# A change to a kernel

A Trainium2 kernel in Tile. Each change is traced through the code before it is run; then its result is given, and at the end why.

## The inputs

From the reference program:

~~~python
D_MODEL = 2048
BATCH = 1
SEQ = 256
DEPTH = 1
MEM_LEN = 256
MLA_HEADS = 8
Q_LORA = 512
KV_LORA = 512
QK_NOPE = 128
QK_ROPE = 64
V_HEAD = 128
ROPE_THETA = 10000.0
MLA_OUT = MLA_HEADS * V_HEAD
CONV_WIDTH = 1024
CONV_K = 3
X_HEADS = 4
X_HEAD_DIM = 256
X_WIDTH = X_HEADS * X_HEAD_DIM
D_FF = 5632
FFN_CONV_K = 3
N_BRANCH = 3
Q_BLOCK = 128
EPS = 1e-6
SPLITS = (Q_LORA, KV_LORA, QK_ROPE, CONV_WIDTH, CONV_WIDTH, CONV_WIDTH, X_WIDTH, N_BRANCH * D_MODEL)
IN_COLS = Q_LORA + KV_LORA + QK_ROPE + 3 * CONV_WIDTH + X_WIDTH + N_BRANCH * D_MODEL
kernel_name = "hybrid_mla_shortconv_memxattn_convffn_encoder"
_drawn_inputs = setup_inputs
def setup_inputs(seed: int = 0) -> dict:
    key = jax.random.key(seed)
    ks = jax.random.split(key, 24)
    L = DEPTH
    f32 = jnp.float32
    def nrm(k, shape, scale):
        return jax.random.normal(k, shape, f32) * scale
    def gain(k, shape):
        return 1.0 + 0.01 * jax.random.normal(k, shape, f32)
    return {
        "x": nrm(ks[0], (BATCH, SEQ, D_MODEL), 1.0),
        "mem": nrm(ks[1], (BATCH, MEM_LEN, D_MODEL), 1.0),
        "positions": jnp.broadcast_to(jnp.arange(SEQ, dtype=jnp.int32), (BATCH, SEQ)),
        "mix_norm": gain(ks[2], (L, D_MODEL)),
        "w_in": nrm(ks[3], (L, D_MODEL, IN_COLS), D_MODEL ** -0.5),
        "q_norm": gain(ks[4], (L, Q_LORA)),
        "w_uq": nrm(ks[5], (L, Q_LORA, MLA_HEADS * (QK_NOPE + QK_ROPE)), Q_LORA ** -0.5),
        "kv_norm": gain(ks[6], (L, KV_LORA)),
        "w_ukv": nrm(ks[7], (L, KV_LORA, MLA_HEADS * (QK_NOPE + V_HEAD)), KV_LORA ** -0.5),
        "w_o_mla": nrm(ks[8], (L, MLA_OUT, D_MODEL), MLA_OUT ** -0.5),
        "conv_w": nrm(ks[9], (L, CONV_K, CONV_WIDTH), CONV_K ** -0.5),
        "w_out_conv": nrm(ks[10], (L, CONV_WIDTH, D_MODEL), CONV_WIDTH ** -0.5),
        "mem_norm": gain(ks[11], (L, D_MODEL)),
        "w_mem_kv": nrm(ks[12], (L, D_MODEL, 2 * X_WIDTH), D_MODEL ** -0.5),
        "w_o_mem": nrm(ks[13], (L, X_WIDTH, D_MODEL), X_WIDTH ** -0.5),
        "gate_bias": nrm(ks[14], (L, N_BRANCH * D_MODEL), 0.01),
        "w_o": nrm(ks[15], (L, D_MODEL, D_MODEL), D_MODEL ** -0.5),
        "ffn_norm": gain(ks[16], (L, D_MODEL)),
        "w_up": nrm(ks[17], (L, D_MODEL, 2 * D_FF), D_MODEL ** -0.5),
        "ffn_conv_w": nrm(ks[18], (L, FFN_CONV_K, 2 * D_FF), FFN_CONV_K ** -0.5),
        "w_down": nrm(ks[19], (L, D_FF, D_MODEL), D_FF ** -0.5),
        "final_norm": gain(ks[20], (D_MODEL,)),
    }
def setup_inputs(seed=0):
    import zlib
    import numpy as np
    out = dict(_drawn_inputs(seed))
    spreads = {}
    factors = {'mix_norm': 5.858,
     'q_norm': 64.0,
     'kv_norm': 64.0,
     'mem_norm': 64.0,
     'gate_bias': 33.803,
     'ffn_norm': 64.0,
     'final_norm': 32.94}
    for name, (base, spread) in spreads.items():
        noise = np.random.default_rng([zlib.crc32(name.encode()), seed]).standard_normal(out[name].shape)
        drawn = base * np.exp(spread * noise) if base else spread * noise
        out[name] = __import__('jax').numpy.asarray(drawn.astype(out[name].dtype))
    for name, factor in factors.items():
        out[name] = (out[name] * factor).astype(out[name].dtype)
    return out
~~~

## The kernel

This version passes the check below.

~~~python
import math
from contextlib import ExitStack
import numpy as np
import concourse.bass as bass
import concourse.tile as tile
from concourse import mybir
from concourse._compat import with_exitstack
from concourse.masks import make_identity
F32 = mybir.dt.float32
F32R = mybir.dt.float32r
I32 = mybir.dt.int32
AF = mybir.ActivationFunctionType
ALU = mybir.AluOpType
AX = mybir.AxisListType
PSUM = bass.MemoryType.PSUM
P = 128
D = 2048
T = 256
KC = D // P
QL = 512
HEADS = 8
NOPE = 128
ROPE = 64
VD = 128
CW = 1024
XH = 4
XD = 256
FF = 5632
NFF = FF // P
NG = 2
GF = NFF // NG
EPS = 1e-6
WB = 2048
COLS = {}
_n = 0
for _name, _w in (
    ("mix", KC), ("mem", KC), ("qn", 4), ("kvn", 4), ("ffn", KC), ("fin", KC),
    ("gb", 3 * KC), ("cw", 3 * 8), ("invf", 1), ("sign", 1),
):
    COLS[_name] = _n
    _n += _w
NCOLS = _n
def _parts(c, bits, n):
    out = []
    for _ in range(n - 1):
        m, e = math.frexp(c)
        part = math.ldexp(round(math.ldexp(m, bits)), e - bits)
        out.append(part)
        c -= part
    out.append(c)
    return [float(np.float32(x)) for x in out]
TWO_PI = 2.0 * math.pi
STEP = 4096.0
COARSE = _parts(TWO_PI * STEP, 7, 5)
FINE = _parts(TWO_PI, 11, 4)
MAGIC = 12582912.0
PI_IN = 3.1415925
@with_exitstack
def tile_kernel(ctx: ExitStack, tc: tile.TileContext, a, out):
    nc = tc.nc
    ctx.enter_context(nc.allow_low_precision(reason="float32r halves hold float32 exactly"))
    const = ctx.enter_context(tc.tile_pool(name="const", bufs=1))
    raws = ctx.enter_context(tc.tile_pool(name="raws", bufs=3))
    his = ctx.enter_context(tc.tile_pool(name="his", bufs=3))
    los = ctx.enter_context(tc.tile_pool(name="los", bufs=2))
    slots = ctx.enter_context(tc.tile_pool(name="slots", bufs=55))
    tmp = ctx.enter_context(tc.tile_pool(name="tmp", bufs=2))
    tiny = ctx.enter_context(tc.tile_pool(name="tiny", bufs=2))
    mmps = ctx.enter_context(tc.tile_pool(name="mmps", bufs=5, space=PSUM))
    atps = ctx.enter_context(tc.tile_pool(name="atps", bufs=3, space=PSUM))
    def f32(ap):
        return ap.bitcast(F32)
    def slot(name, dtype=F32):
        return slots.tile([P, 2 * T], dtype, tag="slot", name=name)
    def half(t, i):
        return t[:, i * T : (i + 1) * T]
    def temp(name):
        tag, bufs = {"hl": ("hl", 2), "t": ("t", 3), "s": ("s", 2), "sq": ("sq", 3)}.get(name, ("w", 8))
        return tmp.tile([P, T], F32, tag=tag, name=name, bufs=bufs)
    cols = const.tile([P, NCOLS], F32, name="cols")
    nc.scalar.dma_start(cols, a["cols"])
    taps = const.tile([P, 6 * NFF], F32, name="taps")
    def col(name, i=0):
        if name == "fcw":
            return taps[:, i : i + 1]
        c = COLS[name] + i
        return cols[:, c : c + 1]
    ident = const.tile([P, P], F32, name="ident")
    make_identity(nc, ident)
    ones = const.tile([P, P], F32, name="ones")
    nc.gpsimd.memset(ones, 1.0)
    mhalf = const.tile([P, 2], F32, name="mhalf")
    nc.gpsimd.memset(mhalf, -0.5)
    def load(src, n=WB, pieces=1):
        raw = raws.tile([P, WB], F32, tag="raw", name="raw")
        w = n // pieces
        for i in range(pieces):
            s = slice(i * w, (i + 1) * w)
            nc.sync.dma_start(raw[:, s], src[:, s])
            yield raw
    def halves(raw, n=WB, pieces=1):
        hi = his.tile([P, WB], F32R, tag="hi", name="hi")
        lo = los.tile([P, WB], F32R, tag="lo", name="lo")
        w = n // pieces
        for i in range(pieces):
            s = slice(i * w, (i + 1) * w)
            nc.scalar.activation(hi[:, s], raw[:, s], AF.Copy)
            nc.vector.tensor_tensor(lo[:, s], raw[:, s], f32(hi[:, s]), op=ALU.subtract)
        return hi, lo
    def block(src, n=WB):
        return halves(next(load(src, n)), n)
    def psum(pool=mmps, tag="mm"):
        return pool.tile([P, 2 * T], F32, tag=tag, name="ps")
    def mm(hi, lo, off, xs):
        ps = psum()
        acc(ps, hi, lo, off, xs, True, True)
        return ps
    def acc(ps, hi, lo, off, xs, first, final):
        n = len(xs)
        for k, x in enumerate(xs):
            s = slice(off + k * P, off + (k + 1) * P)
            start, stop = first and k == 0, final and k == n - 1
            if stop:
                nc.tensor.matmul(ps[:, 0:T], lo[:, s], x[:, 0:T], start=False, stop=False)
                nc.tensor.matmul(ps, hi[:, s], x, start=start, stop=True)
            else:
                nc.tensor.matmul(ps, hi[:, s], x, start=start, stop=False)
                nc.tensor.matmul(ps[:, 0:T], lo[:, s], x[:, 0:T], start=False, stop=False)
    def acc1(ps, hi, lo, off, xs, first, final):
        p1 = ps[:, 0:T]
        n = len(xs)
        for k, x in enumerate(xs):
            s = slice(off + k * P, off + (k + 1) * P)
            start, stop = first and k == 0, final and k == n - 1
            nc.tensor.matmul(p1, hi[:, s], x[:, 0:T], start=start, stop=False)
            nc.tensor.matmul(p1, lo[:, s], x[:, 0:T], start=False, stop=False)
            nc.tensor.matmul(p1, hi[:, s], x[:, T:], start=False, stop=stop)
    def mm1(hi, lo, off, xs):
        ps = psum()
        acc1(ps, hi, lo, off, xs, True, True)
        return ps[:, 0:T]
    def total(ps):
        hl = temp("hl")
        nc.scalar.activation(hl, ps[:, T:], AF.Copy)
        t = temp("t")
        nc.vector.tensor_tensor(t, ps[:, 0:T], hl, op=ALU.add)
        return t
    def split(dst, src, gain=None):
        w = dst.shape[1] // 2
        if gain is None:
            nc.scalar.activation(dst[:, 0:w], src, AF.Copy)
            nc.vector.tensor_tensor(dst[:, w:], src, f32(dst[:, 0:w]), op=ALU.subtract)
        else:
            nc.scalar.activation(dst[:, 0:w], src, AF.Copy, scale=gain)
            nc.vector.scalar_tensor_tensor(
                dst[:, w:], src, gain, f32(dst[:, 0:w]), op0=ALU.mult, op1=ALU.subtract
            )
    def scaled(p1, by, name, gain=None):
        t = temp("t")
        nc.vector.tensor_tensor(t, p1, by, op=ALU.mult)
        d = slot(name, F32R)
        split(d, t, gain)
        return d
    def square_sum(sq, t, first):
        if first:
            nc.scalar.activation(sq, t, AF.Square)
        else:
            s = temp("s")
            nc.scalar.activation(s, t, AF.Square)
            nc.vector.tensor_tensor(sq, sq, s, op=ALU.add)
    def feature_sums(sq):
        ps = atps.tile([P, 2 * T], F32, tag="at", name="psm")
        for h in range(2):
            nc.tensor.matmul(
                ps[:, h : h + 1], sq[:, h * P : (h + 1) * P], ones[:, 0:1], start=True, stop=True
            )
        return ps[:, 0:2]
    def rsqrt(e, name):
        r = const.tile([P, 2], F32, name=name + "r")
        nc.gpsimd.tensor_tensor(r, e, mhalf, op=ALU.pow)
        return r
    def norm_factor(sq, n, name):
        e = tiny.tile([P, 2], F32, tag=name + "e", name=name + "e")
        nc.vector.tensor_scalar(e, feature_sums(sq), 1.0 / n, EPS, op0=ALU.mult, op1=ALU.add)
        return rsqrt(e, name)
    def spread(r, dst=None):
        ps = atps.tile([P, 2 * T], F32, tag="at", name="pss")
        for h in range(2):
            dg = tmp.tile([P, P], F32, tag="dg", name="dg")
            nc.vector.tensor_scalar(dg, ident, r[:, h : h + 1], None, op0=ALU.mult)
            nc.tensor.matmul(ps[:, h * P : (h + 1) * P], ones, dg, start=True, stop=True)
        if dst is None:
            return ps[:, 0:T]
        nc.scalar.activation(dst, ps[:, 0:T], AF.Copy)
        return dst
    class Tokens:
        def __init__(self, src, gain, name):
            self.src, self.gain, self.name = src, gain, name
            self.raw, self.xs = [], []
        def load(self, n):
            i = len(self.raw)
            t = self.raw[-1][0] if i % 2 else slots.tile([P, 2 * T], F32, tag="raw", name="xr", bufs=4)
            o = (i % 2) * T
            nc.sync.dma_start(t[:, o : o + n * T], self.src[:, i * T : (i + n) * T])
            self.raw += [(t, (i + j) % 2) for j in range(n)]
        def split(self, i):
            d = slot(f"{self.name}{i}", F32R)
            split(d, half(*self.raw[i]), col(self.gain, i))
            self.xs.append(d)
        def squares(self):
            sq = temp("sq")
            for i in range(KC):
                square_sum(sq, half(*self.raw[i]), i == 0)
            return sq
    win = iter(range(a["win"].shape[0]))
    def wblock():
        return block(a["win"][next(win)])
    tok = Tokens(a["xT"], "mix", "h")
    xs = tok.xs
    wl = [load(a["wq"][b], pieces=4) for b in range(3)]
    for i in range(4):
        tok.load(1)
        raw = next(wl[0])
        wl[0] = wl[0] if i < 3 else raw
    for b in range(1, 3):
        for i in range(4):
            if i % 2 == 0:
                tok.load(2)
            raw = next(wl[b])
        wl[b] = raw
    for i in range(2):
        tok.load(2)
    first = [psum(atps, "at") for _ in range(2)] + [psum() for _ in range(2)]
    for b in range(4):
        raw = wl[b] if b < 3 else next(load(a["wq"][b]))
        hi, lo = halves(raw, pieces=4)
        for k in range(4 * b, 4 * b + 4):
            tok.split(k)
            for i in range(4):
                acc1(first[i], hi, lo, (4 * (k % 4) + i) * P, [xs[k]], k == 0, k == KC - 1)
    nc.scalar.dma_start(taps, a["taps"])
    rs = norm_factor(tok.squares(), D, "x")
    rsb = spread(rs, const.tile([P, T], F32, name="rsb"))
    rs2 = const.tile([P, 2], F32, name="rs2")
    nc.vector.tensor_tensor(rs2, rs, rs, op=ALU.mult)
    rs2b = const.tile([P, T], F32, name="rs2b")
    nc.vector.tensor_tensor(rs2b, rsb, rsb, op=ALU.mult)
    mem = Tokens(a["memT"], "mem", "m")
    ms = mem.xs
    qx = []
    for i in range(8):
        if i < 4:
            ps = first[i][:, 0:T]
        else:
            ps = mm1(*wblock(), 0, xs)
        qx.append(scaled(ps, rsb, f"qx{i}", XD**-0.5))
        if i >= 4:
            for _ in range(2):
                mem.load(2)
            for k in range(4 * (i - 4), 4 * (i - 3)):
                mem.split(k)
    kx = []
    pend = []
    mb = slot("mb")
    for i in range(8):
        pend.append(mm1(*block(a["wmk"][i]), 0, ms))
        if i == 1:
            rm = norm_factor(mem.squares(), D, "m")
            spread(rm, half(mb, 0))
        if i >= 1:
            for ps in pend:
                kx.append(scaled(ps, half(mb, 0), f"kx{len(kx)}"))
            pend = []
    def values(src, n, nblk, xs, name):
        ps = [psum() for _ in range(2)]
        for b in range(nblk):
            hi, lo = block(src[n * nblk + b])
            for k in range(4):
                x = xs[b * 4 + k]
                s = slice(k * 512, (k + 1) * 512)
                start, stop = b + k == 0, b == nblk - 1 and k == 3
                for h in range(2):
                    xh = x[:, h * P : (h + 1) * P]
                    xl = x[:, T + h * P : T + (h + 1) * P]
                    nc.tensor.matmul(ps[h], xh, hi[:, s], start=start, stop=False)
                    nc.tensor.matmul(ps[h], xh, lo[:, s], start=False, stop=False)
                    nc.tensor.matmul(ps[h], xl, hi[:, s], start=False, stop=stop)
        vs = []
        for h in range(2):
            vh, vl = slot(f"{name}h{n}{h}", F32R), slot(f"{name}l{n}{h}", F32R)
            nc.scalar.activation(vh, ps[h], AF.Copy)
            nc.vector.tensor_tensor(vl, ps[h], f32(vh), op=ALU.subtract)
            vs.append((vh, vl))
        return vs
    vx = [values(a["wmv"], n, 4, ms, "vx") for n in range(2)]
    pos = half(slot("pos", I32), 0)
    nc.scalar.dma_start(pos, a["pos"])
    ang = temp("ang")
    nc.vector.tensor_copy(ang, pos)
    nc.vector.tensor_scalar(ang, ang, col("invf"), None, op0=ALU.mult)
    for unit, parts in ((TWO_PI * STEP, COARSE), (TWO_PI, FINE)):
        n = temp("n")
        nc.vector.tensor_scalar(n, ang, 1.0 / unit, MAGIC, op0=ALU.mult, op1=ALU.add)
        nc.vector.tensor_scalar(n, n, MAGIC, None, op0=ALU.subtract)
        for c in parts:
            nc.vector.scalar_tensor_tensor(ang, n, -c, ang, op0=ALU.mult, op1=ALU.add)
    nc.vector.tensor_scalar(ang, ang, PI_IN, -PI_IN, op0=ALU.min, op1=ALU.max)
    rot = slot("rot")
    cos, sin = half(rot, 0), half(rot, 1)
    neg = temp("neg")
    nc.vector.tensor_scalar(neg, ang, -1.0, None, op0=ALU.mult)
    nc.vector.tensor_tensor(neg, neg, ang, op=ALU.max)
    nc.vector.tensor_scalar(neg, neg, -1.0, math.pi / 2, op0=ALU.mult, op1=ALU.add)
    nc.scalar.activation(sin, ang, AF.Sin)
    nc.scalar.activation(cos, neg, AF.Sin)
    nc.vector.tensor_scalar(sin, sin, col("sign"), None, op0=ALU.mult)
    def rope(x, w):
        sw = slot("sw")
        for q in range(4):
            o = q ^ 1
            nc.scalar.dma_start(
                sw[q * 32 : (q + 1) * 32, 0 : w * T], x[o * 32 : (o + 1) * 32, 0 : w * T]
            )
        for i in range(w):
            nc.vector.tensor_tensor(half(x, i), half(x, i), cos, op=ALU.mult)
            nc.vector.tensor_tensor(half(sw, i), half(sw, i), sin, op=ALU.mult)
            nc.vector.tensor_tensor(half(x, i), half(x, i), half(sw, i), op=ALU.add)
    def attend(terms, row, vslices, name, res):
        ps = atps.tile([P, 2 * T], F32, tag="at", name="pss")
        for h in range(2):
            for i, (q, k, r) in enumerate(terms):
                qh, ql = q[r, h * P : (h + 1) * P], q[r, T + h * P : T + (h + 1) * P]
                kh, kl = k[r, 0:T], k[r, T:]
                nc.tensor.matmul(half(ps, h), qh, kh, start=i == 0, stop=False)
                nc.tensor.matmul(half(ps, h), ql, kh, start=False, stop=False)
                nc.tensor.matmul(half(ps, h), qh, kl, start=False, stop=i == len(terms) - 1)
        nm = tiny.tile([P, 2], F32, tag="nm", name="nm")
        nc.vector.tensor_reduce(
            nm, ps.rearrange("p (h k) -> p h k", h=2), axis=AX.X, op=ALU.max, negate=True
        )
        sm = tiny.tile([P, 2], F32, tag="sm", name="sm")
        p = slot("p")
        for h in range(2):
            nc.scalar.activation(
                half(p, h), half(ps, h), AF.Exp, bias=nm[:, h : h + 1], accum_out=sm[:, h : h + 1]
            )
        rc = tiny.tile([P, 2], F32, tag="rc", name="rc")
        nc.vector.reciprocal(rc, sm)
        for h in range(2):
            nc.vector.scalar_tensor_tensor(
                half(p, h), half(p, h), rc[:, h : h + 1], row, op0=ALU.mult, op1=ALU.mult
            )
        yield
        pst = atps.tile([P, 2 * T], F32, tag="at", name="pst")
        for c in range(2):
            for h in range(2):
                o = c * T + h * P
                nc.tensor.transpose(
                    pst[:, o : o + P], p[:, h * T + c * P : h * T + (c + 1) * P], ident
                )
        ph, pl = slot("ph", F32R), slot("pl", F32R)
        nc.scalar.activation(ph, pst, AF.Copy)
        nc.vector.tensor_tensor(pl, pst, f32(ph), op=ALU.subtract)
        yield
        for j, v in enumerate(vslices):
            po = atps.tile([P, 2 * T], F32, tag="at", name="po")
            for c, (vh, vl) in enumerate(v):
                nc.tensor.matmul(po[:, 0:T], vh, half(ph, c), start=c == 0, stop=False)
                nc.tensor.matmul(po[:, 0:T], vl, half(ph, c), start=False, stop=False)
                nc.tensor.matmul(po[:, 0:T], vh, half(pl, c), start=False, stop=c == 1)
            o = slot(f"{name}{j}", F32R)
            split(o, po[:, 0:T])
            res.append(o)
    every = slice(0, P)
    oa, om = [], []
    kn, qn, qr, vn = {}, {}, {}, {}
    def latent_head(h):
        r = slice(64 * (h % 2), 64 * (h % 2) + 64)
        c = slice((h % 4) * P, (h % 4 + 1) * P)
        return attend(
            [(qn[h], kn[h], every), (qr[h // 2], krs, r)], half(fb, 0),
            [[(vh[:, c], vl[:, c]) for vh, vl in vn[h // 4]]], f"oa{h}_", oa,
        )
    def memory_head(h):
        vsl = []
        for j in range(2):
            c = slice((h % 2) * T + j * P, (h % 2) * T + (j + 1) * P)
            vsl.append([(vh[:, c], vl[:, c]) for vh, vl in vx[h // 2]])
        return attend(
            [(qx[2 * h + i], kx[2 * h + i], every) for i in range(2)], half(mb, 0), vsl,
            f"om{h}_", om,
        )
    flying = []
    def advance(start=None):
        for g in list(flying):
            if next(g, 0) == 0:
                flying.remove(g)
        if start is not None:
            next(start)
            flying.append(start)
    def latent(n, gain, name, heads):
        zs = []
        sq = temp("sq")
        for i in range(n):
            t = temp("t")
            nc.vector.tensor_copy(t, mm1(*wblock(), 0, xs))
            z = slot(f"{name}{i}", F32R)
            split(z, t, col(gain, i))
            zs.append(z)
            square_sum(sq, t, i == 0)
            advance(memory_head(heads.pop(0)) if heads and i % 2 == 1 else None)
        return zs, sq
    heads = list(range(XH))
    zkv, kvsq = latent(4, "kvn", "zkv", heads)
    zq, qsq = latent(4, "qn", "zq", heads)
    advance()
    kr = slot("kr")
    nc.vector.tensor_tensor(half(kr, 0), mm1(*wblock(), 0, xs), rsb, op=ALU.mult)
    rope(kr, 1)
    krs = slot("krs", F32R)
    split(krs, half(kr, 0))
    advance()
    def latent_factor(sq, name, scale):
        e = tiny.tile([P, 2], F32, tag=name + "e", name=name + "e")
        nc.vector.scalar_tensor_tensor(
            e, feature_sums(sq), 1.0 / QL, rs2, op0=ALU.mult, op1=ALU.mult
        )
        nc.vector.tensor_scalar(e, e, EPS, None, op0=ALU.add)
        f = const.tile([P, 2], F32, name=name + "f")
        nc.vector.scalar_tensor_tensor(f, rsqrt(e, name), scale, rs, op0=ALU.mult, op1=ALU.mult)
        return f
    def conv(x, dst, w, wi, wn):
        nc.scalar.activation(dst, x, AF.Copy, scale=col(w, wn + wi))
        nc.vector.scalar_tensor_tensor(
            dst[:, 1:T], x[:, 0 : T - 1], col(w, wi), dst[:, 1:T], op0=ALU.mult, op1=ALU.add
        )
        nc.vector.scalar_tensor_tensor(
            dst[:, 0 : T - 1], x[:, 1:T], col(w, 2 * wn + wi), dst[:, 0 : T - 1],
            op0=ALU.mult, op1=ALU.add,
        )
    yc = []
    def gated_conv():
        for i in range(8):
            v = temp("cv")
            nc.scalar.activation(v, mm1(*wblock(), 0, xs), AF.Copy)
            yield
            nc.vector.tensor_tensor(v, mm1(*wblock(), 0, xs), v, op=ALU.mult)
            nc.vector.tensor_tensor(v, v, rs2b, op=ALU.mult)
            u = temp("u")
            conv(v, u, "cw", i, 8)
            yield
            t = temp("t")
            nc.vector.tensor_tensor(t, mm1(*wblock(), 0, xs), rsb, op=ALU.mult)
            nc.vector.tensor_tensor(u, u, t, op=ALU.mult)
            y = slot(f"yc{i}", F32R)
            split(y, u)
            yc.append(y)
            yield
    def keys(b):
        hi, lo = block(a["wuk"][b])
        for i in range(4):
            kn[4 * b + i] = scaled(mm1(hi, lo, i * 4 * P, zkv), half(fb, 0), f"kn{4 * b + i}")
    def queries(b):
        hi, lo = block(a["wuq"][b])
        for i in range(4):
            qn[4 * b + i] = scaled(mm1(hi, lo, i * 4 * P, zq), half(fb, 1), f"qn{4 * b + i}")
    def rotary_queries():
        hi, lo = block(a["wuq"][2])
        for i in range(2):
            q = slot("qr")
            for j in range(2):
                p1 = mm1(hi, lo, (2 * i + j) * 4 * P, zq)
                nc.vector.tensor_tensor(half(q, j), p1, half(fb, 1), op=ALU.mult)
            rope(q, 2)
            for j in range(2):
                d = slot(f"qr{2 * i + j}", F32R)
                split(d, half(q, j))
                qr[2 * i + j] = d
    gc = gated_conv()
    next(gc)
    fb = slot("fb")
    fkv = latent_factor(kvsq, "kv", 1.0)
    fq = latent_factor(qsq, "q", (NOPE + ROPE) ** -0.5)
    next(gc)
    spread(fkv, half(fb, 0))
    spread(fq, half(fb, 1))
    todo = [None, rotary_queries, lambda: keys(0), lambda: vn.update({0: values(a["wuv"], 0, 1, zkv, "vn")}),
            lambda: queries(0), 0, 1, 2, 3, lambda: keys(1),
            lambda: vn.update({1: values(a["wuv"], 1, 1, zkv, "vn")}), lambda: queries(1),
            4, None, 5, None, 6, None, 7, None, None]
    for job in todo:
        next(gc, None)
        if callable(job):
            job()
            advance()
        else:
            advance(None if job is None else latent_head(job))
    for _ in gc:
        pass
    mg = [slot(f"mg{i}", F32R) for i in range(KC)]
    for pair in range(KC // 2):
        ms_ = [None, None]
        for br, (w, src) in enumerate((("woa", oa), ("woc", yc), ("wom", om))):
            gs = []
            for j in range(2):
                hi, lo = wblock()
                t = total(mm(hi, lo, 0, xs))
                nc.vector.tensor_tensor(t, t, rsb, op=ALU.mult)
                g = temp(f"g{j}")
                nc.scalar.activation(g, t, AF.Sigmoid, bias=col("gb", br * KC + 2 * pair + j))
                gs.append(g)
            hi, lo = block(a[w][pair])
            for j in range(2):
                t = total(mm(hi, lo, j * 8 * P, src))
                if br == 0:
                    ms_[j] = temp(f"mg{j}")
                    nc.vector.tensor_tensor(ms_[j], t, gs[j], op=ALU.mult)
                else:
                    nc.vector.tensor_tensor(t, t, gs[j], op=ALU.mult)
                    nc.vector.tensor_tensor(ms_[j], ms_[j], t, op=ALU.add)
        for j in range(2):
            split(mg[2 * pair + j], ms_[j])
    x2 = [slot(f"xr{i}") for i in range(KC // 2)]
    h2 = []
    fsq = temp("sq")
    for i in range(KC):
        if i % 2 == 0:
            nc.sync.dma_start(x2[i // 2], a["xT"][:, i * T : (i + 2) * T])
        hi, lo = block(a["wo"][i])
        t = total(mm(hi, lo, 0, mg))
        x = half(x2[i // 2], i % 2)
        nc.vector.tensor_tensor(x, x, t, op=ALU.add)
        d = slot(f"h2_{i}", F32R)
        split(d, x, col("ffn", i))
        h2.append(d)
        square_sum(fsq, x, i == 0)
    rfb = []
    def up(c):
        ps = [mm(*block(a["wup"][2 * c + part]), 0, h2) for part in range(2)]
        if not rfb:
            rfb.append(spread(norm_factor(fsq, D, "f"), const.tile([P, T], F32, name="rfb")))
        ab = []
        for part in range(2):
            t = total(ps[part])
            u = temp(f"u{part}")
            nc.vector.tensor_tensor(u, t, rfb[0], op=ALU.mult)
            v = temp(f"v{part}")
            conv(u, v, "fcw", part * NFF + c, 2 * NFF)
            ab.append(v)
        s = temp("si")
        nc.scalar.activation(s, ab[0], AF.Silu)
        nc.vector.tensor_tensor(s, s, ab[1], op=ALU.mult)
        f = slot(f"f{c}", F32R)
        split(f, s)
        return f
    osq = temp("sq")
    olast = temp("s")
    def down(g, fs):
        last = g == NG - 1
        n = len(fs) // 2
        for i in range(KC):
            plain = last and i == KC - 1
            ps = psum()
            for b in range(2):
                hi, lo = block(a["wdn"][(2 * g + b) * KC + i], n=n * P)
                (acc1 if plain else acc)(ps, hi, lo, 0, fs[b * n : (b + 1) * n], b == 0, b == 1)
            t = ps[:, 0:T] if plain else total(ps)
            x = half(x2[i // 2], i % 2)
            nc.vector.tensor_tensor(x, x, t, op=ALU.add)
            if plain:
                nc.scalar.activation(olast, x, AF.Square)
            elif last:
                square_sum(osq, x, i == 0)
            if last:
                nc.scalar.activation(x, x, AF.Copy, scale=col("fin", i))
    ready = []
    for g in range(NG):
        fs = ready + [up(c) for c in range(g * GF + len(ready), (g + 1) * GF)]
        ready = [up((g + 1) * GF)] if g < NG - 1 else []
        down(g, fs)
    e = tiny.tile([P, 2], F32, tag="oe", name="oe")
    for h in range(2):
        ps = atps.tile([P, 2 * T], F32, tag="at", name="psm")
        for i, sq in enumerate((osq, olast)):
            nc.tensor.matmul(
                ps[:, 0:1], sq[:, h * P : (h + 1) * P], ones[:, 0:1], start=i == 0, stop=i == 1
            )
        nc.vector.tensor_scalar(
            e[:, h : h + 1], ps[:, 0:1], 1.0 / D, EPS, op0=ALU.mult, op1=ALU.add
        )
    ob = spread(rsqrt(e, "o"))
    for i in range(KC // 2):
        for j in range(2):
            x = half(x2[i], j)
            nc.vector.tensor_tensor(x, x, ob, op=ALU.mult)
            if i == 0:
                nc.sync.dma_start(out[:, j * T : (j + 1) * T], x)
        if i > 0:
            nc.sync.dma_start(out[:, 2 * i * T : 2 * (i + 1) * T], x2[i])
def _rows(w):
    k, n = w.shape
    return w.reshape(k // P, P, n // P, P).transpose(2, 1, 0, 3)
def _blocks(w, per):
    t = _rows(w)
    n, p, kc, c = t.shape
    return t.reshape(n // per, per, p, kc, c).transpose(0, 2, 1, 3, 4).reshape(n // per, p, -1)
def _wide(w, per):
    k, n = w.shape
    t = w.reshape(k // (P * per), per, P, n // 512, 512).transpose(3, 0, 2, 1, 4)
    return t.reshape(-1, P, per * 512)
def _colmajor(v):
    return np.asarray(v).reshape(-1, P).T
def _layout(x, mem, positions, mix_norm, w_in, q_norm, w_uq, kv_norm, w_ukv, w_o_mla, conv_w,
            w_out_conv, mem_norm, w_mem_kv, w_o_mem, gate_bias, w_o, ffn_norm, w_up, ffn_conv_w,
            w_down, final_norm):
    def feature_major(t):
        return t[0].T.reshape(KC, P, T).transpose(1, 0, 2).reshape(P, KC * T)
    o_kr = 2 * QL
    o_c = o_kr + ROPE
    o_qx = o_c + 3 * CW
    o_g = o_qx + XH * XD
    r = np.arange
    order = [r(o_qx + 4 * P, o_g), r(QL, 2 * QL), r(QL), r(o_kr, o_c), r(o_kr, o_c)]
    for i in range(8):
        order += [o_c + part * CW + i * P + r(P) for part in (0, 2, 1)]
    for pair in range(KC // 2):
        order += [o_g + br * D + 2 * pair * P + r(2 * P) for br in range(3)]
    h = r(HEADS)[:, None]
    nope = (h * (NOPE + ROPE) + r(NOPE)).ravel()
    rot = (h * (NOPE + ROPE) + NOPE + r(ROPE)).ravel()
    keys = (h * (NOPE + VD) + r(NOPE)).ravel()
    vals = (h * (NOPE + VD) + NOPE + r(VD)).ravel()
    inv_freq = (10000.0 ** (-r(0, ROPE, 2) / ROPE)).astype(np.float32)
    sign = np.where(r(P) % 64 < 32, -1.0, 1.0).astype(np.float32)
    cols = [
        _colmajor(mix_norm[0]), _colmajor(mem_norm[0]), _colmajor(q_norm[0]),
        _colmajor(kv_norm[0]), _colmajor(ffn_norm[0]), _colmajor(final_norm),
        _colmajor(gate_bias[0]), _colmajor(conv_w[0]),
        inv_freq[r(P) % 32][:, None], sign[:, None],
    ]
    nb, per = 2 * NG, GF // 2
    dn = w_down[0].reshape(nb, per, P, KC, P).transpose(0, 3, 2, 1, 4).reshape(nb * KC, P, per * P)
    up = _blocks(w_up[0], 1).reshape(2, NFF, P, WB).transpose(1, 0, 2, 3).reshape(2 * NFF, P, WB)
    return {
        "xT": feature_major(x),
        "memT": feature_major(mem),
        "pos": np.broadcast_to(positions[0], (P, T)),
        "cols": np.concatenate(cols, axis=1),
        "taps": _colmajor(ffn_conv_w[0]),
        "wq": _wide(w_in[0][:, o_qx : o_qx + 4 * P], 4),
        "win": _blocks(w_in[0][:, np.concatenate(order)], 1),
        "wmk": _blocks(w_mem_kv[0][:, : XH * XD], 1),
        "wmv": _wide(w_mem_kv[0][:, XH * XD :], 4),
        "wuk": _blocks(w_ukv[0][:, keys], 4),
        "wuv": _wide(w_ukv[0][:, vals], 4),
        "wuq": _blocks(w_uq[0][:, np.concatenate([nope, rot])], 4),
        "woa": _blocks(w_o_mla[0], 2),
        "woc": _blocks(w_out_conv[0], 2),
        "wom": _blocks(w_o_mem[0], 2),
        "wo": _blocks(w_o[0], 1),
        "wup": up,
        "wdn": dn,
    }
def kernel(**inputs):
    import concourse.bacc as _bacc
    from concourse.bass_utils import run_bass_kernel_spmd as _run
    laid = _layout(**{k: np.asarray(v) for k, v in inputs.items()})
    nc = _bacc.Bacc("TRN2", target_bir_lowering=False, num_devices=1)
    arrays, aps = {}, {}
    for name, v in laid.items():
        v = np.ascontiguousarray(v)
        arrays[f"in_{name}"] = v
        aps[name] = nc.dram_tensor(
            f"in_{name}", v.shape, mybir.dt.from_np(v.dtype), kind="ExternalInput"
        ).ap()
    out = nc.dram_tensor("out_0", (P, KC * T), F32, kind="ExternalOutput").ap()
    with tile.TileContext(nc, schedule_with_timeline_sim=True) as tc:
        tile_kernel(tc, aps, out)
    res = _run(nc, [arrays], core_ids=[0]).results[0]["out_0"]
    return np.ascontiguousarray(res.reshape(P, KC, T).transpose(2, 1, 0).reshape(1, T, D))
~~~

## The check

Each version is built for the chip and then run in the instruction-level simulator with its race detector on. The run must end, and the outputs must be finite and agree with the reference within bounds. A version can fail by a data race, a semaphore race, a deadlock, NaN or inf, wrong values, a read of memory that it has not written, or a refusal by the build. The simulator fills memory that was never written with NaN and refuses most reads of bytes that still belong to an earlier tile. Tile gives a tile its slot at its first write; tiles of one tag take their slots in the order in which the code first writes them, while other ready work may be reordered; a deadlock over slots is found when the kernel is built. The race detector takes semaphore waits and drains, with what follows from them, as order. Queue order serves between TensorE's matmuls and transposes, except in the row-tile case below; on another engine it does not order a compute instruction's write after an earlier compute instruction's read, whatever the distance. It also counts as data races, when nothing orders them, two engines on one PSUM bank and 32-partition quadrant, reads included; two matmuls from different row tiles of one tiling mode into one bank and quadrant; and two Pool instructions in which different Q7 cores both read or both write the same 16 partitions, the cores being counted from each operand's start partition. A wait on an engine's compute instruction covers its earlier compute instructions. Most reads of SBUF or PSUM bytes last written under another tensor's name are refused, padding included.

## Change 1, to the kernel above

~~~diff
--- before.py
+++ after.py
@@ -50,6 +50,8 @@
     out.append(c)
     return [float(np.float32(x)) for x in out]
 TWO_PI = 2.0 * math.pi
+WAKE = 8
+TAIL = 4
 STEP = 4096.0
 COARSE = _parts(TWO_PI * STEP, 7, 5)
 FINE = _parts(TWO_PI, 11, 4)
@@ -63,7 +65,7 @@
     raws = ctx.enter_context(tc.tile_pool(name="raws", bufs=3))
     his = ctx.enter_context(tc.tile_pool(name="his", bufs=3))
     los = ctx.enter_context(tc.tile_pool(name="los", bufs=2))
-    slots = ctx.enter_context(tc.tile_pool(name="slots", bufs=55))
+    slots = ctx.enter_context(tc.tile_pool(name="slots", bufs=54))
     tmp = ctx.enter_context(tc.tile_pool(name="tmp", bufs=2))
     tiny = ctx.enter_context(tc.tile_pool(name="tiny", bufs=2))
     mmps = ctx.enter_context(tc.tile_pool(name="mmps", bufs=5, space=PSUM))
@@ -196,7 +198,7 @@
     class Tokens:
         def __init__(self, src, gain, name):
             self.src, self.gain, self.name = src, gain, name
-            self.raw, self.xs = [], []
+            self.raw, self.xs, self.sq = [], [], temp("sq")
         def load(self, n):
             i = len(self.raw)
             t = self.raw[-1][0] if i % 2 else slots.tile([P, 2 * T], F32, tag="raw", name="xr", bufs=4)
@@ -207,17 +209,17 @@
             d = slot(f"{self.name}{i}", F32R)
             split(d, half(*self.raw[i]), col(self.gain, i))
             self.xs.append(d)
-        def squares(self):
-            sq = temp("sq")
-            for i in range(KC):
-                square_sum(sq, half(*self.raw[i]), i == 0)
-            return sq
+    def square(tok, k):
+        square_sum(tok.sq, half(*tok.raw[k]), k == 0)
     win = iter(range(a["win"].shape[0]))
     def wblock():
         return block(a["win"][next(win)])
+    wake = psum(atps, "at")
+    for i in range(WAKE):
+        nc.tensor.matmul(wake[:, 0:P], ones, ident, start=True, stop=True)
     tok = Tokens(a["xT"], "mix", "h")
     xs = tok.xs
-    wl = [load(a["wq"][b], pieces=4) for b in range(3)]
+    wl = [load(a["wkv"][b], pieces=4) for b in range(3)]
     for i in range(4):
         tok.load(1)
         raw = next(wl[0])
@@ -232,41 +234,54 @@
         tok.load(2)
     first = [psum(atps, "at") for _ in range(2)] + [psum() for _ in range(2)]
     for b in range(4):
-        raw = wl[b] if b < 3 else next(load(a["wq"][b]))
+        raw = wl[b] if b < 3 else next(load(a["wkv"][b]))
         hi, lo = halves(raw, pieces=4)
         for k in range(4 * b, 4 * b + 4):
             tok.split(k)
             for i in range(4):
                 acc1(first[i], hi, lo, (4 * (k % 4) + i) * P, [xs[k]], k == 0, k == KC - 1)
+            square(tok, k)
     nc.scalar.dma_start(taps, a["taps"])
-    rs = norm_factor(tok.squares(), D, "x")
-    rsb = spread(rs, const.tile([P, T], F32, name="rsb"))
-    rs2 = const.tile([P, 2], F32, name="rs2")
-    nc.vector.tensor_tensor(rs2, rs, rs, op=ALU.mult)
-    rs2b = const.tile([P, T], F32, name="rs2b")
-    nc.vector.tensor_tensor(rs2b, rsb, rsb, op=ALU.mult)
+    def latent(p1, z, sq, gain, i):
+        split(z, p1, col(gain, i))
+        square_sum(sq, p1, i == 0)
     mem = Tokens(a["memT"], "mem", "m")
     ms = mem.xs
-    qx = []
-    for i in range(8):
-        if i < 4:
-            ps = first[i][:, 0:T]
-        else:
-            ps = mm1(*wblock(), 0, xs)
-        qx.append(scaled(ps, rsb, f"qx{i}", XD**-0.5))
-        if i >= 4:
-            for _ in range(2):
-                mem.load(2)
-            for k in range(4 * (i - 4), 4 * (i - 3)):
-                mem.split(k)
+    zkv = [slot(f"zkv{i}", F32R) for i in range(4)]
+    zq = [slot(f"zq{i}", F32R) for i in range(4)]
+    kvsq, qsq = temp("sq"), temp("sq")
+    for i in range(4):
+        latent(first[i][:, 0:T], zkv[i], kvsq, "kvn", i)
+    for i in range(4):
+        latent(mm1(*wblock(), 0, xs), zq[i], qsq, "qn", i)
+        if i == 0:
+            rs = norm_factor(tok.sq, D, "x")
+            rsb = spread(rs, const.tile([P, T], F32, name="rsb"))
+            rs2 = const.tile([P, 2], F32, name="rs2")
+            nc.vector.tensor_tensor(rs2, rs, rs, op=ALU.mult)
+            rs2b = const.tile([P, T], F32, name="rs2b")
+            nc.vector.tensor_tensor(rs2b, rsb, rsb, op=ALU.mult)
+        for _ in range(2):
+            mem.load(2)
+        for k in range(4 * i, 4 * i + 4):
+            mem.split(k)
+            square(mem, k)
+    def latent_factor(sq, name, scale):
+        e = tiny.tile([P, 2], F32, tag=name + "e", name=name + "e")
+        nc.vector.scalar_tensor_tensor(
+            e, feature_sums(sq), 1.0 / QL, rs2, op0=ALU.mult, op1=ALU.mult
+        )
+        nc.vector.tensor_scalar(e, e, EPS, None, op0=ALU.add)
+        f = const.tile([P, 2], F32, name=name + "f")
+        nc.vector.scalar_tensor_tensor(f, rsqrt(e, name), scale, rs, op0=ALU.mult, op1=ALU.mult)
+        return f
     kx = []
     pend = []
     mb = slot("mb")
     for i in range(8):
         pend.append(mm1(*block(a["wmk"][i]), 0, ms))
         if i == 1:
-            rm = norm_factor(mem.squares(), D, "m")
-            spread(rm, half(mb, 0))
+            spread(norm_factor(mem.sq, D, "m"), half(mb, 0))
         if i >= 1:
             for ps in pend:
                 kx.append(scaled(ps, half(mb, 0), f"kx{len(kx)}"))
@@ -292,7 +307,12 @@
             nc.vector.tensor_tensor(vl, ps[h], f32(vh), op=ALU.subtract)
             vs.append((vh, vl))
         return vs
-    vx = [values(a["wmv"], n, 4, ms, "vx") for n in range(2)]
+    vx = []
+    fb = const.tile([P, 2 * T], F32, name="fb")
+    for n in range(2):
+        vx.append(values(a["wmv"], n, 4, ms, "vx"))
+        f = latent_factor(*((kvsq, "kv", 1.0), (qsq, "q", (NOPE + ROPE) ** -0.5))[n])
+        spread(f, half(fb, n))
     pos = half(slot("pos", I32), 0)
     nc.scalar.dma_start(pos, a["pos"])
     ang = temp("ang")
@@ -325,15 +345,15 @@
             nc.vector.tensor_tensor(half(x, i), half(x, i), cos, op=ALU.mult)
             nc.vector.tensor_tensor(half(sw, i), half(sw, i), sin, op=ALU.mult)
             nc.vector.tensor_tensor(half(x, i), half(x, i), half(sw, i), op=ALU.add)
+    def products(q, k):
+        return [(q[:, 0:T], k[:, 0:T]), (q[:, T:], k[:, 0:T]), (q[:, 0:T], k[:, T:])]
     def attend(terms, row, vslices, name, res):
         ps = atps.tile([P, 2 * T], F32, tag="at", name="pss")
         for h in range(2):
-            for i, (q, k, r) in enumerate(terms):
-                qh, ql = q[r, h * P : (h + 1) * P], q[r, T + h * P : T + (h + 1) * P]
-                kh, kl = k[r, 0:T], k[r, T:]
-                nc.tensor.matmul(half(ps, h), qh, kh, start=i == 0, stop=False)
-                nc.tensor.matmul(half(ps, h), ql, kh, start=False, stop=False)
-                nc.tensor.matmul(half(ps, h), qh, kl, start=False, stop=i == len(terms) - 1)
+            for i, (q, k) in enumerate(terms):
+                nc.tensor.matmul(
+                    half(ps, h), q[:, h * P : (h + 1) * P], k, start=i == 0, stop=i == len(terms) - 1
+                )
         nm = tiny.tile([P, 2], F32, tag="nm", name="nm")
         nc.vector.tensor_reduce(
             nm, ps.rearrange("p (h k) -> p h k", h=2), axis=AX.X, op=ALU.max, negate=True
@@ -371,14 +391,14 @@
             o = slot(f"{name}{j}", F32R)
             split(o, po[:, 0:T])
             res.append(o)
-    every = slice(0, P)
     oa, om = [], []
     kn, qn, qr, vn = {}, {}, {}, {}
     def latent_head(h):
         r = slice(64 * (h % 2), 64 * (h % 2) + 64)
+        e = half(qr[h // 2], h % 2)
         c = slice((h % 4) * P, (h % 4 + 1) * P)
         return attend(
-            [(qn[h], kn[h], every), (qr[h // 2], krs, r)], half(fb, 0),
+            products(qn[h], kn[h]) + [(e, krs[:, 0:T]), (e[r], krs[r, T:])], half(fb, 0),
             [[(vh[:, c], vl[:, c]) for vh, vl in vn[h // 4]]], f"oa{h}_", oa,
         )
     def memory_head(h):
@@ -387,8 +407,8 @@
             c = slice((h % 2) * T + j * P, (h % 2) * T + (j + 1) * P)
             vsl.append([(vh[:, c], vl[:, c]) for vh, vl in vx[h // 2]])
         return attend(
-            [(qx[2 * h + i], kx[2 * h + i], every) for i in range(2)], half(mb, 0), vsl,
-            f"om{h}_", om,
+            products(qx[2 * h], kx[2 * h]) + products(qx[2 * h + 1], kx[2 * h + 1]), half(mb, 0),
+            vsl, f"om{h}_", om,
         )
     flying = []
     def advance(start=None):
@@ -398,37 +418,33 @@
         if start is not None:
             next(start)
             flying.append(start)
-    def latent(n, gain, name, heads):
-        zs = []
-        sq = temp("sq")
-        for i in range(n):
-            t = temp("t")
-            nc.vector.tensor_copy(t, mm1(*wblock(), 0, xs))
-            z = slot(f"{name}{i}", F32R)
-            split(z, t, col(gain, i))
-            zs.append(z)
-            square_sum(sq, t, i == 0)
-            advance(memory_head(heads.pop(0)) if heads and i % 2 == 1 else None)
-        return zs, sq
-    heads = list(range(XH))
-    zkv, kvsq = latent(4, "kvn", "zkv", heads)
-    zq, qsq = latent(4, "qn", "zq", heads)
-    advance()
-    kr = slot("kr")
-    nc.vector.tensor_tensor(half(kr, 0), mm1(*wblock(), 0, xs), rsb, op=ALU.mult)
-    rope(kr, 1)
-    krs = slot("krs", F32R)
-    split(krs, half(kr, 0))
-    advance()
-    def latent_factor(sq, name, scale):
-        e = tiny.tile([P, 2], F32, tag=name + "e", name=name + "e")
-        nc.vector.scalar_tensor_tensor(
-            e, feature_sums(sq), 1.0 / QL, rs2, op0=ALU.mult, op1=ALU.mult
-        )
-        nc.vector.tensor_scalar(e, e, EPS, None, op0=ALU.add)
-        f = const.tile([P, 2], F32, name=name + "f")
-        nc.vector.scalar_tensor_tensor(f, rsqrt(e, name), scale, rs, op0=ALU.mult, op1=ALU.mult)
-        return f
+    raw = next(load(a["wkr"], KC * ROPE))
+    wk = his.tile([P, WB], F32R, tag="hi", name="wk")
+    wk4 = wk.rearrange("p (k h c) -> p k h c", k=KC, h=2)
+    raw3 = raw[:, 0 : KC * ROPE].rearrange("p (k c) -> p k c", k=KC)
+    nc.scalar.activation(wk4[:, :, 0, :], raw3, AF.Copy)
+    nc.vector.tensor_tensor(wk4[:, :, 1, :], raw3, f32(wk4[:, :, 0, :]), op=ALU.subtract)
+    ps = psum()
+    for k, x in enumerate(xs):
+        nc.tensor.matmul(ps, wk[:, k * P : (k + 1) * P], x, start=k == 0, stop=k == KC - 1)
+    both = total(ps)
+    qx = []
+    for i in range(8):
+        qx.append(scaled(mm1(*wblock(), 0, xs), rsb, f"qx{i}", XD**-0.5))
+        if i == 0:
+            fold = tmp.tile([P, P], F32, tag="dg", name="fold")
+            for h in range(2):
+                nc.vector.tensor_tensor(
+                    fold[:, 64 * h : 64 * h + 64], ident[:, 0:64], ident[:, 64:], op=ALU.add
+                )
+            ps = atps.tile([P, 2 * T], F32, tag="at", name="psk")
+            nc.tensor.matmul(ps[:, 0:T], fold, both, start=True, stop=True)
+            kr = slot("kr")
+            nc.vector.tensor_tensor(half(kr, 0), ps[:, 0:T], rsb, op=ALU.mult)
+            rope(kr, 1)
+            krs = slot("krs", F32R)
+            split(krs, half(kr, 0))
+        advance(memory_head(i // 2) if i % 2 == 1 else None)
     def conv(x, dst, w, wi, wn):
         nc.scalar.activation(dst, x, AF.Copy, scale=col(w, wn + wi))
         nc.vector.scalar_tensor_tensor(
@@ -472,19 +488,20 @@
                 p1 = mm1(hi, lo, (2 * i + j) * 4 * P, zq)
                 nc.vector.tensor_tensor(half(q, j), p1, half(fb, 1), op=ALU.mult)
             rope(q, 2)
+            lows = slot("ql", F32R)
             for j in range(2):
                 d = slot(f"qr{2 * i + j}", F32R)
-                split(d, half(q, j))
+                for e in range(2):
+                    r, o = (slice(64 * n, 64 * n + 64) for n in (e, 1 - e))
+                    x, low = half(q, j)[r], half(lows, j)[r]
+                    nc.scalar.activation(half(d, e)[r], x, AF.Copy)
+                    nc.vector.tensor_tensor(low, x, f32(half(d, e)[r]), op=ALU.subtract)
+                    nc.gpsimd.dma_start(half(d, e)[o], low)
                 qr[2 * i + j] = d
     gc = gated_conv()
     next(gc)
-    fb = slot("fb")
-    fkv = latent_factor(kvsq, "kv", 1.0)
-    fq = latent_factor(qsq, "q", (NOPE + ROPE) ** -0.5)
-    next(gc)
-    spread(fkv, half(fb, 0))
-    spread(fq, half(fb, 1))
-    todo = [None, rotary_queries, lambda: keys(0), lambda: vn.update({0: values(a["wuv"], 0, 1, zkv, "vn")}),
+    advance()
+    todo = [rotary_queries, lambda: keys(0), lambda: vn.update({0: values(a["wuv"], 0, 1, zkv, "vn")}),
             lambda: queries(0), 0, 1, 2, 3, lambda: keys(1),
             lambda: vn.update({1: values(a["wuv"], 1, 1, zkv, "vn")}), lambda: queries(1),
             4, None, 5, None, 6, None, 7, None, None]
@@ -538,7 +555,7 @@
     def up(c):
         ps = [mm(*block(a["wup"][2 * c + part]), 0, h2) for part in range(2)]
         if not rfb:
-            rfb.append(spread(norm_factor(fsq, D, "f"), const.tile([P, T], F32, name="rfb")))
+            rfb.append(spread(norm_factor(fsq, D, "f"), half(fb, 0)))
         ab = []
         for part in range(2):
             t = total(ps[part])
@@ -620,7 +637,7 @@
     o_qx = o_c + 3 * CW
     o_g = o_qx + XH * XD
     r = np.arange
-    order = [r(o_qx + 4 * P, o_g), r(QL, 2 * QL), r(QL), r(o_kr, o_c), r(o_kr, o_c)]
+    order = [r(QL), r(o_qx, o_g)]
     for i in range(8):
         order += [o_c + part * CW + i * P + r(P) for part in (0, 2, 1)]
     for pair in range(KC // 2):
@@ -647,7 +664,8 @@
         "pos": np.broadcast_to(positions[0], (P, T)),
         "cols": np.concatenate(cols, axis=1),
         "taps": _colmajor(ffn_conv_w[0]),
-        "wq": _wide(w_in[0][:, o_qx : o_qx + 4 * P], 4),
+        "wkv": _wide(w_in[0][:, QL : 2 * QL], 4),
+        "wkr": w_in[0][:, o_kr:o_c].reshape(KC, P, ROPE).transpose(1, 0, 2).reshape(P, KC * ROPE),
         "win": _blocks(w_in[0][:, np.concatenate(order)], 1),
         "wmk": _blocks(w_mem_kv[0][:, : XH * XD], 1),
         "wmv": _wide(w_mem_kv[0][:, XH * XD :], 4),
~~~

### Trace

1. The diff, hunk by hunk.
- `WAKE`, `TAIL` constants; `TAIL` is unused.
- `slots` bufs 55 to 54.
- `Tokens` gains `self.sq = temp("sq")` (tag "sq", 3 slots); `squares()` becomes `square(tok, k)` per chunk.
- `wake`: one "at" PSUM tile, 8 matmuls `ones`×`ident`.
- The first loop loads `wkv` in place of `wq`, so `first[0..3]` hold the kv latent.
- New `latent(p1, z, sq, gain, i)` runs `split` and `square_sum` directly on PSUM; `zkv`, `zq`, `kvsq`, `qsq` move up; `rs`, `rsb`, `rs2`, `rs2b` are built at `i == 0` of the zq loop.
- `latent_factor` moves up; `fb` becomes a const tile [128, 512], filled beside `vx`.
- `attend` takes (q, k) pairs from `products`; the rotary term becomes `(e, krs[:, 0:T]), (e[r], krs[r, T:])`.
- The rotary key comes from `wkr` through `wk` (tag "hi"), `both` (tag "t"), `fold` (tag "dg"), `psk` ("at").
- `qx` and the memory heads move into that loop.
- `rotary_queries` writes hi on one partition half and DMAs lo into the other.
- `rfb` reuses `half(fb, 0)`; the layout gains `wkv`, `wkr` and a new `order`.

2. Tag "sq", 3 slots, by first write: `tok.sq` (k=0), `kvsq`, `qsq` (zq loop, i=0), then `mem.sq` at `square(mem, 0)`. Does the fourth deadlock? It needs `tok.sq` released, whose last reader is `feature_sums` in `norm_factor(tok.sq, D, "x")`, written earlier in the same trip. That needs an "at" tile. `first[0]` and `first[1]` are released by the four `latent(first[i]...)` calls, which need only "slot", "sq" and "s" tiles. `kvsq` and `qsq` die in `latent_factor`, long before `fsq`. The cycle does not form.

3. Tag "at", 3 banks: `wake`, `first[0]`, `first[1]`. `wake` has no reader, so its release follows the eighth matmul, and `psm` can take that bank. All eight have `start=True, stop=True` into [128,128] fp32, same row tile, and TensorE queue order covers them. `ones` and `ident` are written above.

4. Tag "raw" in `slots`, 4 slots. The x loads: i=0 opens tile A, i=1 reuses it; i=2,3 tile B; each `load(2)` opens a new tile, 8 tiles in all. In the passing code each tile stayed live until `squares()`, which were ready work needing only "sq" and "s" slots. Now `square(tok, k)` follows each split, so tile A frees after k=1 and the fifth tile can load. For mem, trip i loads 2 tiles and consumes chunks 4i..4i+3 at once: at most 2 are needed per trip.

5. `latent` on PSUM. `split(z, p1, gain)`: ScalarE `activation(dst[:, 0:w], src, AF.Copy, scale=gain)`, then VectorE `scalar_tensor_tensor(dst[:, w:], src, gain, f32(dst[:, 0:w]))` with one PSUM tensor input, which is legal. Then `square_sum` issues ScalarE `activation(sq or s, t, AF.Square)` on the same `p1`. Can the Square overlap the VectorE read? The VectorE read waits for the Copy through `dst`. The Square has no data edge to the VectorE read. The Trainium skill, "PSUM — Partial Sum Buffer", states that two engines on one bank and quadrant collide, reads against reads included. Tile's bank overlap tracker serializes any same-bank pair of two engines within one tensor, and both reads are of one tile, so a wait is placed between them. This closes on that tracker alone.

6. Rotary key values. `wk4[:, k, 0, :]` is hi and `wk4[:, k, 1, :]` is lo, 16·2·64 = 2048 = `WB`, all columns written. `wk[:, k*P:(k+1)*P]` as stationary gives output rows 0..63 = hi·x and rows 64..127 = lo·x; N = 512 fills one bank. `both` adds x-hi and x-lo halves. `fold[p, 64h+c] = ident[p, c] + ident[p, 64+c]` is 1 when p mod 64 = c, so `fold.T @ both` gives row m = both[m mod 64] + both[64 + m mod 64]: the key, doubled over both halves as the old duplicated `r(o_kr, o_c)` gave. `both` is the oldest of tag "t"; only one more "t" tile (in `scaled`, i=0) is written before its reader, 2 of 3 slots.

7. The new score term. `half(d, e)[r]` holds q-hi of head e, `half(d, e)[o]` holds q-lo. For h=0: rows 0..63 hi, 64..127 lo; for h=1 the reverse. Against `krs[:, 0:T]` (k-hi on both halves) the K=128 matmul gives qh·kh + ql·kh. `(e[r], krs[r, T:])` gives qh·kl. `qr[2i+j]` and `h // 2`, `h % 2` match the old head mapping. Every byte of `d` is written: 2 halves × 2 partition ranges. Each `lows` range is written before its DMA reads it; the VectorE inputs share start partition `r`. The DMA has a float32r destination, which the Trainium skill, "DMA: Bandwidth & Descriptors", treats as a cast allowed only from GpSimd, and the line is `nc.gpsimd.dma_start`.

8. Row tiles in `pss`. For odd h the last matmul of query half 0 uses rows 64..127 with K=64; its neighbours are K=128 matmuls, another tiling mode. The K=64 matmul of half 1 uses the same `r`, so one tile never sees two row tiles of the 64-row mode. Different heads use different tiles; a reused bank is ordered through the reads of the earlier tile. `start=True` on half 1 clears bank bits after half 0 has finished, leaving its data.

9. Peak of tag "slot", 54 slots. At `values` n=1: xs 16, zkv 4, zq 4, ms 16, mb 1, kx 8, vx[0] 4 = 53. `vh`, `vl` of n=1 are written only after `ps[h]` stops, near the last `ms` read; `ms[0..11]` are released earlier, after their blocks. So 41 + 4 + 4 fits. At n=0: 49 + 4 = 53. In the qx loop: 16+8+1+8+8 = 41, `rot`, `krs` 43, `kr`/`sw` brief. Trip i=1: 2 qx + p = 46. Trip i=2: qx2, ph, pl, with qx0,1 and kx0,1 released, 45. Later trips add 2 om and 2 qx while releasing 4, so the count stays below 50. In the latent phase: xs 16, z 8, om 8, rot, krs = 34 once the memory heads end, with vx[1] 4 and mb briefly more; qr 4, kn 4, vn 4, qn 4 give 50, zq stays, yc adds about 2, p/ph/pl 3 makes about 54, less `rot`, which dies after `rotary_queries`. With yc at 1 when head 0 starts and 2 by head 2, while each head frees qn and kn and adds one oa, the peak is about 53. The passing code had the same sets plus `fb` in 55; the change drops one `next(gc)` ahead, so pressure is no higher.

10. `todo`: 20 jobs; head 7 starts at index 17 and two `None` jobs advance it to its end, so `oa` has 8 entries. Memory head 2 starts at i=5 and ends at i=7; head 3 starts at i=7, advances at the new `advance()` and after `rotary_queries`, so `om` is complete and in order.

11. Space: a slot less (−2048 B), `fb` +2048 B, `rfb` −1024 B per partition: the total shrinks. `wblock` order is 4 zq, 8 qx, 24 conv, 48 gate blocks, matching `order`. `half(fb, 0)` is rewritten after its last readers by a tracked write on the same tile.

12. No fault is certain. The riskiest new access is the ScalarE Square beside the VectorE read of one PSUM bank in `latent`, closed by Tile's same-tensor bank serialization; next is the slot count near 54 in step 9, and the float32r DMA, closed by `nc.gpsimd.dma_start`. The forecast is a pass.

Verdict before the run: it passes the check (chance of passing: 66 in 100).

### Result

The version passed the check.

## Why change 1 passed

A near version deadlocked:

~~~text
DeadlockException: Deadlock detected!
Tile xr_115 (needed by I-116, InstDMACopy from kernel.py::206) is waiting for a slot of tag 'raw' of pool 'slots' (bufs=4); all of that tag's slots are held by xr_101, xr_106, xr_111, xr_95.
Tile raw_736 (needed by I-737, InstDMACopy from kernel.py::101) is waiting for a slot of tag 'raw' (without tag= or offset=, a tile's tag is its name) of pool 'raws' (bufs=3); all of that tag's slots are held by raw_443, raw_584, raw_660.
Tile lo_446 (needed by I-448, InstTensorTensor from kernel.py::110) is waiting for a slot of tag 'lo' (without tag= or offset=, a tile's tag is its name) of pool 'los' (bufs=2); all of that tag's slots are held by lo_273, lo_345.
[cut]
~~~

From that version to this one (the hunks that bear on the fault; 7 others are left out):

~~~diff
--- before.py
+++ after.py
@@ -199,5 +199,5 @@
         def __init__(self, src, gain, name):
             self.src, self.gain, self.name = src, gain, name
-            self.raw, self.xs = [], []
+            self.raw, self.xs, self.sq = [], [], temp("sq")
         def load(self, n):
             i = len(self.raw)
@@ -210,9 +210,6 @@
             split(d, half(*self.raw[i]), col(self.gain, i))
             self.xs.append(d)
-    def squares(tok):
-        sq = temp("sq")
-        for i in range(KC):
-            square_sum(sq, half(*tok.raw[i]), i == 0)
-        return sq
+    def square(tok, k):
+        square_sum(tok.sq, half(*tok.raw[k]), k == 0)
     win = iter(range(a["win"].shape[0]))
     def wblock():
@@ -244,4 +241,5 @@
             for i in range(4):
                 acc1(first[i], hi, lo, (4 * (k % 4) + i) * P, [xs[k]], k == 0, k == KC - 1)
+            square(tok, k)
     nc.scalar.dma_start(taps, a["taps"])
     def latent(p1, z, sq, gain, i):
@@ -258,5 +256,5 @@
         latent(mm1(*wblock(), 0, xs), zq[i], qsq, "qn", i)
         if i == 0:
-            rs = norm_factor(squares(tok), D, "x")
+            rs = norm_factor(tok.sq, D, "x")
             rsb = spread(rs, const.tile([P, T], F32, name="rsb"))
             rs2 = const.tile([P, 2], F32, name="rs2")
~~~

The tightest place is tag "raw" of pool `slots`: `bufs=4`, while the x tokens take 8 `xr` tiles. The load into the fifth tile needs an earlier tile released, so that tile's Squares must run before `first` completes. `square(tok, k)` inside the first loop secures this: `tok.sq` is the first "sq" tile written, and the first `xr` tile is free after chunks 0 and 1.

The deciding rule is Tile's: tiles of one tag are first written in code order. In the near version `squares(tok)` ran at `i == 0` of the zq loop, so its `sq` had to follow `kvsq` and `qsq`. `kvsq` reads `first[0]`, which needs all 16 chunks and therefore the fifth `xr` tile, and that tile needs a slot that only those squares free. The message shows this end of the cycle: `xr_115` waits on tag 'raw' (bufs=4), held by `xr_95`, `xr_101`, `xr_106`, `xr_111`. The "sq" link is read from the code, not from the printed message; the waits of `raw_736` and `lo_446` are likely consequences. That build gave no program.

The original kernel also squared late, but `tok.squares()` wrote the first "sq" and "s" tiles, so that work could be moved ahead. The passing version was not run on a chip.

The trace in hindsight. Step 4 decided it, with the "sq" order of step 2, though step 12 did not rank this risk. Step 9 miscounts: "41 + 4 + 4" counts `vx[0]` twice, 53 − 12 + 4 = 45; "makes about 54" is 50 + 2 + 3 = 55 before `rot` leaves; "yc at 1 when head 0 starts" is 2, after six `next(gc)` calls; "drops one `next(gc)` ahead" is two, since `rotary_queries` now follows call 2, not call 4. Its peak of "about 53" was an estimate; the build settles that 54 slots suffice. Step 5 rested on Tile's bank tracker; the run found no PSUM race in `latent`, in the simulator only.

To carry over. When a change moves code so that other tiles of a tag are written ahead of a late reader's output tile, check whether those tiles depend on loads whose slots only that reader frees. List the first writes of the tag in code order against the `bufs` of the input tag.
